# A change to a kernel

A Trainium2 kernel in raw Bass. Each change is traced through the code before it is run; then its result is given, and at the end why.

## The inputs

From the reference program:

~~~python
D_MODEL = 1024
BATCH = 1
SEQ = 512
DEPTH = 1
DEC_BATCH = 8
DEC_SEQ = 1
PAST_LEN = 4096
PAGE_SIZE = 128
HEAD_SIZE = 64
C_RWKV = D_MODEL // 2
N_RWKV_HEADS = C_RWKV // HEAD_SIZE
D_DECAY_LORA = 64
D_ICLR_LORA = 64
D_GATE_LORA = 128
GN_EPS = 64e-5
C_CONV = D_MODEL // 2
CONV_WIDTH = 31
N_MEM = 256
N_XHEADS = 4
XHEAD_DIM = D_MODEL // N_XHEADS
D_FF = -(-8 * D_MODEL // (3 * 256)) * 256
W_RWKV = 3 * C_RWKV + D_DECAY_LORA + D_ICLR_LORA + D_GATE_LORA
W_IN = W_RWKV + 2 * C_CONV + 2 * D_MODEL
NORM_EPS = 1e-6
LN_EPS = 1e-5
kernel_name = "rwkv7_conformer_gated_hybrid_step"
~~~

The reference program's inputs, by name, type and shape:

~~~text
x_prompt: float32 [1, 512, 1024]
x_sample: float32 [8, 1, 1024]
mem_prompt: float32 [1, 256, 1024]
state_rwkv: float32 [1, 8, 8, 64, 64]
state_shift: float32 [1, 8, 1792]
state_conv: float32 [1, 8, 30, 512]
cache_mem_k: float32 [1, 8, 256, 4, 256]
cache_mem_v: float32 [1, 8, 256, 4, 256]
w_in: float32 [1, 1024, 4864]
tshift_mu: float32 [1, 1792]
decay_w0: float32 [1, 512]
decay_w2: float32 [1, 64, 512]
iclr_a0: float32 [1, 512]
iclr_a2: float32 [1, 64, 512]
gate_g2: float32 [1, 128, 512]
k_k: float32 [1, 512]
k_a: float32 [1, 512]
r_k: float32 [1, 8, 64]
lnx_g: float32 [1, 512]
lnx_b: float32 [1, 512]
w_out_rwkv: float32 [1, 512, 1024]
glu_b: float32 [1, 1024]
conv_w: float32 [1, 31, 512]
conv_b: float32 [1, 512]
conv_ln_g: float32 [1, 512]
conv_ln_b: float32 [1, 512]
w_pw: float32 [1, 512, 1024]
b_pw: float32 [1, 1024]
merge_gate_b: float32 [1, 2048]
w_out: float32 [1, 1024, 1024]
g_mix_pre: float32 [1, 1024]
g_mix_post: float32 [1, 1024]
g_mem: float32 [1, 1024]
w_q: float32 [1, 1024, 1024]
w_k: float32 [1, 1024, 1024]
w_v: float32 [1, 1024, 1024]
w_o_x: float32 [1, 1024, 1024]
g_x_pre: float32 [1, 1024]
g_x_post: float32 [1, 1024]
g_ffn_pre: float32 [1, 1024]
g_ffn_post: float32 [1, 1024]
w_gate_up: float32 [1, 1024, 5632]
w_down: float32 [1, 2816, 1024]
~~~

## The kernel

This version passes the check below. Parts that the changes do not touch are left out, as marked.

~~~python
import concourse.bass as bass
from concourse import mybir
F32 = mybir.dt.float32
F32R = mybir.dt.float32r
ALU = mybir.AluOpType
ACT = mybir.ActivationFunctionType
AX = mybir.AxisListType
P = 128
D = 1024
KT = D // P
T = 512
B = 8
NT = T + B
HALF = NT // 2
C = 512
NP = C // P
HS = 64
NC = T // HS
# ... lines 19 to 38 left out
B_MIX = 54
B_OUT = 70
B_Q = 78
B_O = 86
B_UP = 94
B_DOWN = 138
N_BLOCKS = B_DOWN + 3 * KT
DOWN_KT = (8, 8, 6)
# ... lines 47 to 53 stand in the diff
N_STEPS = len(STEPS)
def emptied(engine, pair, upto):
    per_pair = sum(engine in e for _, _, e in STEPS)
    return pair * per_pair + sum(engine in e for _, _, e in STEPS[:upto])
def hybrid_step_kernel(nc, A, O):
# ... lines 59 to 63 left out
    def buf(name, shape, dt=F32):
        size = 4
        for n in shape[1:]:
            size *= n
        t = nc.alloc_sbuf_tensor_at(name, shape, dt, offset=cursor[0])
        cursor[0] += (size + 31) // 32 * 32
        assert cursor[0] <= nc.sbuf_usable_end, (name, cursor[0])
        return t
    ident = buf("ident", [P, P])
    stack_id = buf("stack_id", [P, HS])
    head_ones = buf("head_ones", [P, P])
    head_mean = buf("head_mean", [P, P])
# ... lines 76 to 83 left out
    w_raw = buf("w_raw", [P, RAW_SLOTS, KT, P])
    w_hi = buf("w_hi", [P, 2, KT, P], F32R)
    w_lo = buf("w_lo", [P, 2, KT, P], F32R)
    h_hi = buf("h_hi", [P, KT, NT], F32R)
    h_lo = buf("h_lo", [P, KT, NT], F32R)
# ... lines 89 to 114 left out
    tmp2 = buf("tmp2", [P, NT])
    kh = buf("kh", [P, NT])
    glu_sig = rs
    glu = buf("glu", [P, TAPS - 1 + NT])
    ar = buf("ar", [P, NC, 2, HS])
# ... lines 120 to 127 stand in the diff
    wg = buf("wg", [P, NC, 2 * HS])
    h_add = buf("h_add", [P, NC, HS])
    s_all = buf("s_all", [P, NC + 1, HS])
    pair_end = cursor[0]
    cursor[0] = shared
    x_tok = buf("x_tok", [P, T // P, D])
    xs_tok = buf("xs_tok", [B, D])
    x_fm = buf("x_fm", [P, KT, NT])
# ... lines 136 to 170 left out
    x_res = buf("x_res", [P, KT, NT])
# ... lines 172 to 205 left out
    ps = nc.alloc_psum_tensor("ps", [P, 8, 512], F32)
    def sem(name):
        return nc.alloc_semaphore(name)
# ... lines 209 to 215 stand in the diff
    x_taken_v, x_taken_a = sem("x_taken_v"), sem("x_taken_a")
    pair_consts, lora_landed = sem("pair_consts"), sem("lora_landed")
    norm_squares, norm_stats, norm_rsqrt = sem("norm_squares"), sem("norm_stats"), sem("norm_rsqrt")
    norm_scaled, norm_hi, norm_lo = sem("norm_scaled"), sem("norm_hi"), sem("norm_lo")
    class Norm:
        squares, stats, rsqrt, scaled, hi, lo = (norm_squares, norm_stats, norm_rsqrt, norm_scaled, norm_hi, norm_lo)
        def __init__(self, turn):
            self.turn, self.tiles = turn, KT * turn
    n_mix, n_mem, n_x, n_ffn = Norm(0), Norm(1), Norm(2), Norm(3)
    act_chain, dve_chain = sem("act_chain"), sem("dve_chain")
    counts = {"a": 0, "v": 0}
    def link_a(ins, n=1):
# ... lines 228 to 239 left out
    step_mm, step_v, step_a = sem("step_mm"), sem("step_v"), sem("step_a")
    def prm_col(name, i):
        at = 0
# ... lines 243 to 252 left out
    def dense(pe, b, s, x_hi, x_lo, kts=KT, k0=0, x0=0, width=HALF, parts=2, first=True, last=True,
              taken=None, x_ready=None, more=0):
        pe.wait_ge(w_lo_ready, b + 1 + more)
        if taken is not None:
            pe.wait_ge(out_taken[s], taken)
        for k in range(k0, k0 + kts):
            if x_ready is not None:
                pe.wait_ge(x_ready[0], x_ready[1] + k + 1)
            for n, (w, x) in enumerate(((w_hi, x_hi), (w_hi, x_lo), (w_lo, x_hi))):
                for a in range(parts):
                    mm = nc.tensor.matmul(ps[:, 2 * s + a, 0:width], w[:, b % 2, k, :],
                                          x[:, x0 + k, a * width:(a + 1) * width],
                                          start=(first and k == 0 and n == 0),
                                          stop=(last and k == block_kts(b) - 1 and n == 2))
        if k0 + kts == block_kts(b):
            mm.then_inc(block_done, 1)
    def block_kts(b):
        if B_MIX <= b < B_OUT:
            return KT // 2
        return DOWN_KT[(b - B_DOWN) % 3] if b >= B_DOWN else KT
    def split_hi(b, more=0, more4=0):
# ... lines 274 to 280 stand in the diff
            for a in range(parts):
                mm = nc.tensor.matmul(ps[:, 6 + a, 0:width], mean[:, :], src(k)[:, a * width:(a + 1) * width],
                                      start=(k == 0), stop=(k == tiles - 1))
            if k == tiles - 1:
                mm.then_inc(norm.stats, 1)
    def act_rsqrt(norm, out, src, eps_col):
        nc.scalar.wait_ge(norm.stats, norm.turn + 1)
        link_a(nc.scalar.activation(out, src, ACT.Ln, bias=eps_col))
        nc.scalar.activation(out, out, ACT.Exp, scale=-0.5).then_inc(norm.rsqrt, 1)
    def act_split(norm, src, hi, tiles=KT):
        for k in range(tiles):
            nc.scalar.wait_ge(norm.scaled, norm.tiles + k + 1)
            nc.scalar.activation(hi[:, k], src[:, k], ACT.Copy).then_inc(norm.hi, 1)
    def dve_scale_split(norm, x, scale, gain, tmp, lo, hi, tiles=KT):
        nc.vector.wait_ge(norm.rsqrt, norm.turn + 1)
        for k in range(tiles + 1):
# ... lines 297 to 299 left out
            if k:
                nc.vector.wait_ge(norm.hi, norm.tiles + k)
                nc.vector.tensor_tensor(lo[:, k - 1], tmp[:, k - 1], hi[:, k - 1].bitcast(F32), ALU.subtract
                                        ).then_inc(norm.lo, 1)
# ... lines 304 to 316 left out
    class Post:
        squares, added, stats, rsqrt, x_ready = post_squares, post_added, post_stats_mm, post_rsqrt, post_x_ready
        def __init__(self, turn, taken):
            self.turn, self.tiles, self.taken = turn, KT * turn, taken
    p_mix, p_x, p_ffn = Post(0, B_Q // 2), Post(1, B_UP // 2), Post(2, (B_DOWN + KT) // 2)
# ... lines 322 to 337 left out
    vec_turned, weighed, win_landed, win_turned = sem("vec_turned"), sem("weighed"), sem("win_landed"), sem("win_turned")
    x2_landed, x2_taken_a, x2_taken_v, x2_turned = sem("x2_landed"), sem("x2_taken_a"), sem("x2_taken_v"), sem("x2_turned")
    y_landed, y_ready, y_turn_a, y_turn_v = sem("y_landed"), sem("y_ready"), sem("y_turn_a"), sem("y_turn_v")
# ... lines 341 to 347 stand in the diff
        @block.sync
        def _(sp):
            def load(b, src, more=0, kts=KT):
                if not (isinstance(b, int) and b < RAW_SLOTS):
                    sp.wait_ge(w_lo_ready, b - RAW_SLOTS + 1 + more)
                sp.dma_start(w_raw[:, b % RAW_SLOTS, 0:kts], src).then_inc(w_landed[b % RAW_SLOTS], 16)
            for b in range(B_GB):
                load(b, w_in_v[:, :, in_column(b):in_column(b) + P])
            with sp.Fori(0, KT // 4) as i:
# ... lines 357 to 362 left out
            with sp.Fori(0, KT // 2) as i:
                for u in range(4):
                    name = ("w_pw", "w_out_rwkv")[u % 2]
                    load(B_MIX + u, weight_view(name)[:, :, bass.ds(i * (2 * P) + P * (u // 2), P)],
                         more=4 * i, kts=KT // 2)
# ... lines 368 to 412 left out
            with sp.Fori(0, KT // 4) as i:
                for u in range(12):
                    kts, k0 = DOWN_KT[u % 3], sum(DOWN_KT[:u % 3])
                    load(B_DOWN + u, weight_view("w_down")[:, k0:k0 + kts, bass.ds(i * (4 * P) + P * (u // 3), P)],
                         more=12 * i, kts=kts)
            for j in range(4):
                (sp.wait_ge(y_turn_a, j // 2 + 1) if j % 2 == 0 else sp.wait_ge(y_turn_v, j // 2 + 1))
                sp.dma_start(y_prompt[0, P * j:P * j + P, :], y_tok[:, j]).then_inc(stored, 16)
            sp.wait_ge(y_turn_a, 3)
            sp.dma_start(y_sample[:, 0, :], ys_tok[:, :]).then_inc(stored, 16)
            sp.wait_ge(stored, 5 * 16)
            sp.wait_ge(state_stored, 6 * 16)
            sp.wait_ge(mem_stored, 32)
# ... lines 426 to 442 stand in the diff
                pool.affine_select(out=t[:, 0:HS], in_=t[:, 0:HS], compare_op=ALU.is_gt, fill=0.0, base=HS,
                                   pattern=[[0, HS]], channel_multiplier=-1).then_inc(consts_made, 1)
                pool.affine_select(out=t[:, HS:P], in_=t[:, HS:P], compare_op=ALU.is_ge, fill=0.0, base=-HS,
# ... lines 446 to 452 stand in the diff
                                   pattern=[[1, HS]], channel_multiplier=-1).then_inc(consts_made, 1)
                pool.affine_select(out=mask_t[r, 0, :], in_=mask_t[r, 0, :], compare_op=ALU.is_gt, fill=0.0, base=0,
# ... lines 455 to 467 stand in the diff
            def turn_rows(rows, extra, bank_of, landed, waits, done):
                for j in range(KT + 1):
                    waits(j)
                    if j == 0:
                        pe.wait_ge(landed, 32)
                    if j < KT:
                        for t in range(T // P):
                            mm = tr(ps[:, bank_of(j), P * t:P * t + P], rows[:, t, P * j:P * j + P], ident[:, :])
                    else:
                        for k in range(KT):
                            mm = tr(ps[:, bank_of(j), B * k:B * k + B], extra[:, P * k:P * k + P], ident[0:B, 0:B])
                    mm.then_inc(done, 1)
            def x_waits(taken_a, taken_v):
                def waits(j):
# ... lines 482 to 488 stand in the diff
            mm.then_inc(prm_turned, 1)
            pe.wait_ge(shift_landed, 16)
# ... lines 491 to 497 stand in the diff
            def small(out, lhsT, rhs, start=True, stop=True):
                return nc.tensor.matmul(out, lhsT, rhs, start=start, stop=stop)
            def lora_product(bank, w, x):
                for a in range(2):
                    mm = small(ps[:, bank + a, 0:HALF], w, x[:, a * HALF:(a + 1) * HALF])
                mm.then_inc(lora_mm, 1)
            def step(p, k):
                name, q, _ = STEPS[k]
# ... lines 506 to 508 left out
                else:
                    upto = k - 1 if k < N_LOCKSTEP else min(k, N_STEPS - 2)
                    pe.wait_ge(step_v, emptied("v", p, upto))
                    pe.wait_ge(step_a, emptied("a", p, upto))
                base = 4 + 2 * q if k < N_LOCKSTEP else 0
                if name == "chain":
                    bank, c = (4, 6)[q % 2], q
# ... lines 516 to 520 left out
                for j in range(4):
                    c = 4 * q + j
                    for h in range(2):
                        r = slice(HS * h, HS * h + HS)
                        wide = ps[r, base, 2 * HS * j:2 * HS * (j + 1)]
                        one = ps[r, base, HS * j:HS * (j + 1)]
                        if name == "gram_b":
                            mm = small(wide, bi[r, c, 0, :], ar[r, c, :, :])
                        elif name == "gram_k":
                            mm = small(wide, kt_fm[r, c, :], ar[r, c, :, :])
                        elif name == "gram_a":
                            mm = small(wide, ar[r, c, 0, :], bi[r, c, :, :])
                        elif name == "tok_kv":
                            small(wide[:, 0:HS], kh_fm[r, c, :], stack_id[r, :])
                            mm = small(wide[:, HS:2 * HS], xs[r, 2, HS * c:HS * (c + 1)], stack_id[r, :])
                        elif name == "tok_b":
                            mm = small(one, bh_fm[r, c, :], stack_id[r, :])
# ... lines 538 to 560 stand in the diff
            for p in range(NP):
                b0, cols = first_block(p), slice(P * p, P * p + P)
                if p:
                    pe.wait_ge(step_v, emptied("v", p, 0))
                    pe.wait_ge(step_a, emptied("a", p, 0))
                lora_product(4, lora_w[0:HS, cols], lora[0:HS, 0, :])
                lora_product(6, lora_w[HS:P, cols], lora[HS:P, 0, :])
                dense(pe, b0, b0 % 2, h_hi, h_lo, taken=b0 // 2)
# ... lines 569 to 582 left out
                for n in range(NC - 1):
                    step(p, N_LOCKSTEP + n)
                    take = parts[len(parts) * n // (NC - 1):len(parts) * (n + 1) // (NC - 1)]
# ... lines 586 to 593 left out
            pe.wait_ge(step_a, emptied("a", NP, 0))
            pe.wait_ge(step_v, emptied("v", NP, 0))
# ... lines 596 to 617 left out
            for j in range(2):
                if j == 1:
                    pe.wait_ge(n_mem.rsqrt, n_mem.turn + 1)
# ... lines 621 to 680 left out
            pe.wait_ge(out_taken[1], B_MIX // 2)
            pe.wait_ge(out_taken[0], B_MIX // 2)
            pe.wait_ge(gn_rsqrt, NP)
            for src, which in ((kt, 0), (v_fm, 1)):
                if which:
                    pe.wait_ge(k_tok_ready, 1)
                for m in range(2):
                    for k in range(KT):
                        at = KT * m + k
# ... lines 690 to 698 left out
            def post_stats(post):
                pe.wait_ge(post.added, post.tiles + KT)
# ... lines 701 to 703 left out
            def next_stats(post, norm):
                pe.wait_ge(post.rsqrt, post.turn + 1)
                pe_stats(norm, lambda k: y_buf[:, k], model_mean, KT)
            for m in range(KT):
                b = B_OUT + m
                dense(pe, b, b % 2, h_hi, h_lo, taken=b // 2, x_ready=(mixed_lo, 0) if m == 0 else None)
                if m == 3:
                    pe.wait_ge(v_tok_ready, 1)
                    turn_rows(x_tok2, xs_tok2, lambda j: 4 + j % 4, x2_landed, x_waits(x2_taken_a, x2_taken_v),
# ... lines 713 to 724 left out
            pe.wait_ge(n_x.rsqrt, n_x.turn + 1)
# ... lines 726 to 781 left out
            for m in range(KT):
                b = B_O + m
                dense(pe, b, b % 2, h_hi, h_lo, taken=b // 2)
                if m == 0:
                    for j in range(N_SHIFT):
                        mm = tr(ps[0:1 + B, 4 + j // 4, P * (j % 4):P * (j % 4) + P], p_last[:, j, :], ident[:, :])
                    mm.then_inc(state_turned, 1)
                if m == 1:
                    pe.wait_ge(shift_taken, 1)
                    for c in range(NP):
                        tr(ps[0:TAPS - 1, 4, P * c:P * c + P], glu_last[:, c, :], ident[:, :])
                        tr(ps[0:B, 5, P * c:P * c + P], glu_s[:, c, :], ident[:, :])
                        mm = tr(ps[0:HS, 6, P * c:P * c + P], s_final[:, c, :], ident[:, :])
                    mm.then_inc(state_turned, 1)
# ... lines 796 to 806 stand in the diff
                    b, o = B_DOWN + u, B_DOWN + u // 3
# ... lines 808 to 824 stand in the diff
            act.dma_start(x_tok[:, :, :], A["x_prompt"][0].rearrange("(t p) d -> p t d", p=P)).then_inc(x_landed, 16)
            act.dma_start(xs_tok[:, :], A["x_sample"][:, 0, :]).then_inc(x_landed, 16)
            at = 0
            for name, rows in VECTORS:
# ... lines 829 to 831 left out
                act.dma_start(p_rows[at:at + rows, 1, :], src).then_inc(prm_landed, 16)
                at += rows
            assert at == P
            act.dma_start(p_rows[0:N_SHIFT, 2, :], A["tshift_mu"][0].rearrange("(r p) -> r p", p=P)
                          ).then_inc(prm_landed, 16)
            act.dma_start(p_rows[0:TAPS * NP, 0, :], A["conv_w"][0].rearrange("t (c p) -> (t c) p", p=P)
# ... lines 838 to 843 stand in the diff
            act.wait_ge(x_turned, KT + 1)
            go(x_fm[:, :, T:NT], ps[:, 0, 0:KT * B].rearrange("p (k b) -> p k b", b=B), ACT.Copy).then_inc(x_taken_a, 1)
            act.wait_ge(x_taken_a, KT // 2 + 1)
# ... lines 847 to 853 stand in the diff
            act.dma_start(lora_w[0:HS, :], A["decay_w2"][0]).then_inc(lora_landed, 16)
            act.dma_start(lora_w[HS:P, :], A["iclr_a2"][0]).then_inc(lora_landed, 16)
            act.dma_start(gate_w[:, :], A["gate_g2"][0]).then_inc(lora_landed, 16)
            act.wait_ge(pair_consts, 1)
            act.wait_ge(prm_ready, 1)
            def tile_out(b, j, tile):
                act.wait_ge(block_done, b + 1)
                go(two(p_ext[:, j, 1:1 + NT]), out_view(b % 2), ACT.Copy).then_inc(out_taken[b % 2], 1)
# ... lines 862 to 868 stand in the diff
                if b == 2:
                    go(lora[0:HS, 0], lora[0:HS, 0], ACT.Tanh).then_inc(lora_ready, 1)
                    go(lora[:, 1], lora[:, 1], ACT.Sigmoid).then_inc(lora_ready, 1)
            def gate_out(b, dst, col):
                act.wait_ge(block_done, b + 1)
                go(two(dst), out_view(b % 2), ACT.Sigmoid, bias=col).then_inc(out_taken[b % 2], 1)
            def step_out(p, k):
                name, q, engines = STEPS[k]
# ... lines 877 to 879 left out
                cs, base = slice(4 * q, 4 * q + 4), 4 + 2 * q
                wide = ps[:, base, :].rearrange("p (c n) -> p c n", c=4)
                one = ps[:, base, 0:4 * HS].rearrange("p (c n) -> p c n", c=4)
# ... lines 883 to 895 stand in the diff
                    ins = go(h_add[:, cs, :], one, ACT.Copy)
                elif name == "y":
                    ins = go(y_fm[:, p, 4 * HS * q:4 * HS * (q + 1)], ps[:, 5 + 2 * q, 0:4 * HS], ACT.Copy)
                ins.then_inc(step_a, 1)
            for p in range(NP):
                b0 = first_block(p)
# ... lines 902 to 911 left out
                go(two(g_fm[:, p]), ps[:, 4:6, 0:HALF], ACT.Copy).then_inc(lora_taken, 1)
# ... lines 913 to 915 left out
                act.wait_ge(out_taken[b0 % 2], b0 // 2 + 1)
# ... lines 917 to 944 left out
            act.wait_ge(step_v, emptied("v", NP, 0))
            act.wait_ge(step_a, emptied("a", NP, 0))
# ... lines 947 to 955 left out
            go(mem_fm[:, :, :], ps[:, 4:8, :].rearrange("p b (k n) -> p (b k) n", k=2), ACT.Copy).then_inc(mem_taken, 1)
# ... lines 957 to 962 left out
            go(vt1[:, :, :], ps[0:B, 4:8, :], ACT.Copy).then_inc(vec_taken, 1)
# ... lines 964 to 968 left out
            go(vt2[:, :, :], ps[0:B, 4:6, :], ACT.Copy).then_inc(vec_taken, 1)
# ... lines 970 to 993 left out
            act.wait_ge(n_mem.lo, n_mem.tiles + KT)
            link_a(go(two(rs[:, :]), ps[:, 6:8, 0:HALF], ACT.Ln, bias=eps[:, 2:3]))
            go(rs[:, :], rs[:, :], ACT.Exp, scale=-0.5).then_inc(ln_rsqrt, 1)
            def key_out(m):
                b = B_K + m
                act.wait_ge(block_done, b + 1)
                go(kt[:, m], ps[:, 2 * (b % 2), 0:MEM], ACT.Copy).then_inc(out_taken[b % 2], 1)
# ... lines 1001 to 1006 left out
            for c in range(NP):
                go(h_hi[:, c], conv_y[:, c], ACT.Copy).then_inc(conv_hi, 1)
# ... lines 1009 to 1042 left out
            for j in range(NP):
                act.wait_ge(rwkv_made, j + 1)
                go(h_hi[:, NP + j], y_fm[:, j], ACT.Copy).then_inc(rwkv_hi, 1)
            key_out(7)
            with act.Fori(0, KT // 4) as i:
                for u in range(4):
                    b = B_V + u
                    split_hi(b + 1, more=4 * i, more4=i)
                    act.wait_ge(block_done, b + 1 + 4 * i)
                    go(v_fm[:, bass.ds(4 * i + u, 1)], ps[:, 2 * (b % 2), 0:MEM], ACT.Copy).then_inc(out_taken[b % 2], 1)
            act.wait_ge(ss_stored, 16)
            act.wait_ge(mem_back, 1)
            go(k_tok[:, :, :].rearrange("p m d -> p (m d)"), ps[:, 4:8, :].rearrange("p b n -> p (b n)"), ACT.Copy
# ... lines 1056 to 1064 stand in the diff
            for m in range(KT):
                act.wait_ge(merged, m + 1)
                go(h_hi[:, m], gate_b[:, m], ACT.Copy).then_inc(mixed_hi, 1)
# ... lines 1068 to 1070 left out
            def post_square(post, o, done, m):
                act.wait_ge(block_done, done)
                if m >= 2:
                    act.wait_ge(post.added, post.tiles + m - 1)
                go(two(sq_tmp[:, m % 2]), out_view(o % 2), ACT.Square).then_inc(post.squares, 1)
            def x_squares(post, norm):
                for k in range(KT):
                    act.wait_ge(post.x_ready, post.tiles + k + 1)
                    go(y_buf[:, k], x_res[:, k], ACT.Square).then_inc(norm.squares, 1)
# ... lines 1080 to 1102 left out
            go(q_tok[:, :], ps[0:B, 0:2, :].rearrange("p a n -> p (a n)"), ACT.Copy).then_inc(q_taken, 1)
# ... lines 1104 to 1111 left out
            def take_prob_t(h):
# ... lines 1113 to 1115 left out
                go(prob_t[:, :, :], ps[:, 0:2, :], ACT.Copy).then_inc(prob_t_ready, 1)
            def o_high(h):
                act.wait_ge(weighed, h + 1)
                go(h_hi[:, 2 * h:2 * h + 2, 0:T], ps[:, 2:4, :], ACT.Copy).then_inc(o_hi, 1)
# ... lines 1120 to 1134 left out
            for m in range(KT):
                split_hi(B_O + m + 1)
                if m == 1:
                    act.wait_ge(state_turned, 1)
                    go(shift_out[:, :, :], ps[0:1 + B, 4:8, :].rearrange("p b (j n) -> p (b j) n", n=P)[:, 0:N_SHIFT],
                       ACT.Copy).then_inc(shift_taken, 1)
# ... lines 1141 to 1171 left out
            for m in range(KT):
# ... lines 1173 to 1175 left out
                post_square(p_ffn, B_DOWN + m, B_DOWN + 3 * m + 3, m)
            act_rsqrt(p_ffn, two(rs[:, :]), ps[:, 6:8, 0:HALF], eps[:, 0:1])
            for j in (0, 2):
                act.wait_ge(y_turns, j + 1)
                go(y_tok[:, j].rearrange("p (a n) -> p a n", a=2), ps[:, 2 * j:2 * j + 2, :], ACT.Copy).then_inc(y_turn_a, 1)
            act.wait_ge(y_turns, 5)
            go(ys_tok[:, :].rearrange("p (a n) -> p a n", a=2), ps[0:B, 0:2, :], ACT.Copy).then_inc(y_turn_a, 1)
        @block.vector
# ... lines 1184 to 1196 stand in the diff
            dve_scale_split(n_mix, x_fm, rs[:, :], "g_mix_pre", h_fm, h_lo, h_hi)
            dve.wait_ge(n_mix.lo, n_mix.tiles + KT)
            dve.wait_ge(shift_turned, 1)
            dve.wait_ge(consts_made, N_CONSTS)
# ... lines 1201 to 1222 left out
            def step_out(p, k):
# ... lines 1224 to 1227 left out
                if name == "chain":
                    tt(s_all[:, q + 1, :], ps[:, (4, 6)[q % 2], 0:HS], h_add[:, q, :], ALU.add).then_inc(step_v, 1)
                    return
                cs, base = slice(4 * q, 4 * q + 4), 4 + 2 * q
                wide = ps[:, base, :].rearrange("p (c n) -> p c n", c=4)
# ... lines 1233 to 1242 stand in the diff
                        c = 4 * q + j
                        last = e_dec[:, HS * c + HS - 1:HS * c + HS]
                        ins = stt(wg[:, c, HS:2 * HS], stack_id[:, :], last, wide[:, j, HS:2 * HS], ALU.mult, ALU.add)
                ins.then_inc(step_v, 1)
            def chunks(ap):
                return ap.rearrange("p (c t) -> p c t", t=HS)
            for p in range(NP):
                b0 = first_block(p)
# ... lines 1251 to 1257 left out
                tt(sig[:, 0:T], cum[:, :], sig[:, 0:T], ALU.subtract).then_inc(cum_ready, 1)
# ... lines 1259 to 1262 left out
                stt(tmp2[:, :], r, prm_col("r_k", p), kh[:, :], ALU.mult, ALU.mult).then_inc(rk_ready, 1)
# ... lines 1264 to 1267 left out
                link_v(tt(tmp1[:, :], kkn[:, :], iclr[:, :], ALU.mult))
                dve.wait_ge(lora_mm, 5 * p + 5)
                tt(two(bonus[:, p]), ps[:, 4:6, 0:HALF], two(v), ALU.mult).then_inc(bonus_taken, 1)
                dve.wait_ge(decays_ready, p + 1)
                stt(ar[:, :, 0, :], chunks(kkn[:, 0:T]), -1.0, chunks(sig[:, 0:T]), ALU.mult, ALU.mult)
                tt(ar[:, :, 1, :], chunks(xs[:, 0, 0:T]), chunks(e_dec[:, :]), ALU.mult)
                tt(bi[:, :, 0, :], chunks(tmp1[:, 0:T]), chunks(cum[:, :]), ALU.mult)
# ... lines 1275 to 1281 stand in the diff
                V.tensor_copy(s_vec[:, 3, p, :], tmp1[:, T:NT])
                V.tensor_copy(s_vec[:, 5, p, :], xs[:, 2, T:NT]).then_inc(fm_ready, 1)
                dve.wait_ge(block_done, b0 + 2)
                dve.wait_ge(out_taken[b0 % 2], b0 // 2 + 1)
                stt(two(glu[:, TAPS - 1:TAPS - 1 + NT]), out_view((b0 + 1) % 2), prm_col("glu_b", p), two(glu_sig[:, :]),
                    ALU.add, ALU.mult).then_inc(out_taken[(b0 + 1) % 2], 1)
                dve.wait_ge(out_taken[(b0 + 1) % 2], (b0 + 1) // 2 + 1)
                V.tensor_copy(glu_last[:, p, :], glu[:, T:T + TAPS - 1])
                link_v(V.tensor_copy(glu_s[:, p, :], glu[:, T + TAPS - 1:]))
                V.tensor_copy(eps_copy[:, :], eps[:, :]).then_inc(val_taken, 1)
# ... lines 1292 to 1298 stand in the diff
                assert tap == TAPS
                for n in range(N_LOCKSTEP, N_STEPS):
                    step_out(p, n)
                dve.wait_ge(step_v, emptied("v", p, N_STEPS))
                link_v(V.tensor_copy(s_final[:, p, :], s_all[:, NC, :]))
# ... lines 1304 to 1318 left out
            dve.wait_ge(n_mem.lo, n_mem.tiles + KT)
# ... lines 1320 to 1332 left out
            V.tensor_reduce(vs_y[:, :], ss_tmp[:, :, :], AX.X, ALU.add).then_inc(ys_made, 1)
            dve.wait_ge(ln_mean, 1)
            for c in range(NP):
                tt(two(conv_y[:, c]), two(conv_y[:, c]), ps[:, 4:6, 0:HALF], ALU.subtract).then_inc(ln_centred, 1)
# ... lines 1337 to 1341 left out
            for c in range(NP):
                dve.wait_ge(conv_hi, c + 1)
                tt(h_lo[:, c], conv_y[:, c], h_hi[:, c].bitcast(F32), ALU.subtract).then_inc(conv_lo, 1)
# ... lines 1345 to 1352 left out
            def gn_scale(j):
# ... lines 1354 to 1358 left out
                tt(y_fm[:, j], y_fm[:, j], g_fm[:, j], ALU.mult).then_inc(rwkv_made, 1)
# ... lines 1360 to 1367 left out
            for j in range(NP):
                dve.wait_ge(rwkv_hi, j + 1)
                tt(h_lo[:, NP + j], y_fm[:, j], h_hi[:, NP + j].bitcast(F32), ALU.subtract).then_inc(rwkv_lo, 1)
# ... lines 1371 to 1374 left out
            with dve.Fori(0, KT // 2) as i:
                for j in range(2):
                    ga = gate_a[:, bass.ds(2 * i + j, 1)].rearrange("p o (a b) -> p (o a) b", a=2)
                    gb = gate_b[:, bass.ds(2 * i + j, 1)].rearrange("p o (a b) -> p (o a) b", a=2)
                    m_no, taken = B_MIX + 2 * j, B_MIX // 2 + j + 1
# ... lines 1380 to 1383 left out
                    tt(ga, out_view(1), ga, ALU.mult).then_inc(out_taken[1], 1)
                    dve.wait_ge(out_taken[0], taken + 2 * i)
                    dve.wait_ge(out_taken[1], taken + 2 * i)
                    tt(gb, ga, gb, ALU.add).then_inc(merged, 1)
            dve.wait_ge(merged, KT)
            for m in range(KT):
                dve.wait_ge(mixed_hi, m + 1)
                tt(h_lo[:, m], gate_b[:, m], h_hi[:, m].bitcast(F32), ALU.subtract).then_inc(mixed_lo, 1)
            def post_take(post, o, m):
                dve.wait_ge(post.squares, post.tiles + m + 1)
                V.tensor_copy(two(y_buf[:, m]), out_view(o % 2)).then_inc(out_taken[o % 2], 1)
                if m:
                    dve.wait_ge(post.added, post.tiles + m)
# ... lines 1397 to 1400 left out
            def post_add(post, gain):
                dve.wait_ge(post.rsqrt, post.turn + 1)
                dve.wait_ge(out_taken[0], post.taken)
                dve.wait_ge(out_taken[1], post.taken)
                for k in range(KT):
                    link_v(stt(y_buf[:, k], y_buf[:, k], prm_col(gain, k), rs[:, :], ALU.mult, ALU.mult))
                    tt(x_res[:, k], x_res[:, k], y_buf[:, k], ALU.add).then_inc(post.x_ready, 1)
            for m in range(KT):
                post_take(p_mix, B_OUT + m, m)
                if m == 3:
                    for j in range(1, KT, 2):
                        dve.wait_ge(x2_turned, j + 1)
                        V.tensor_copy(x_res[:, j, 0:T], ps[:, 4 + j % 4, :]).then_inc(x2_taken_v, 1)
# ... lines 1414 to 1416 left out
            dve.wait_ge(p_mix.x_ready, p_mix.tiles + KT)
# ... lines 1418 to 1490 left out
            dve.wait_ge(p_x.x_ready, p_x.tiles + KT)
            dve_scale_split(n_ffn, x_res, rs[:, :], "g_ffn_pre", y_buf, h_lo, h_hi)
            with dve.Fori(0, FT // 2) as i:
                for j in range(2):
# ... lines 1495 to 1499 left out
                    tt(two(f_tmp[:, j]), out_view(1), two(silu[:, :]), ALU.mult).then_inc(out_taken[1], 1)
                    dve.wait_ge(out_taken[1], B_UP // 2 + j + 1 + 2 * i)
                    dve.wait_ge(f_hi_ready, 2 * i + j + 1)
                    at = bass.ds(2 * i + j, 1)
                    tt(f_lo[:, at].rearrange("p o n -> p (o n)"), f_tmp[:, j],
                       f_hi[:, at].rearrange("p o n -> p (o n)").bitcast(F32), ALU.subtract).then_inc(f_lo_ready, 1)
# ... lines 1506 to 1508 left out
            for j in (1, 3):
                dve.wait_ge(y_turns, j + 1)
# ... lines 1511 to 1530 left out
~~~

## The check

Each version is built for the chip and then run in the instruction-level simulator with its race detector on. The run must end, and the outputs must be finite and agree with the reference within bounds. A version can fail by a data race, a semaphore race, a deadlock, NaN or inf, wrong values, a read of memory that it has not written, or a refusal by the build. The simulator fills memory that was never written with NaN and refuses most reads of bytes that still belong to an earlier tile.

## Change 1, to the kernel above

~~~diff
--- before.py
+++ after.py
@@ -47,7 +47,7 @@
 RAW_SLOTS = 4
 STEP_ENGINES = [("gram_b", "v"), ("gram_k", "v"), ("gram_a", "v"), ("tok_kv", "a"), ("tok_b", "a"), ("akv", "a"),
                 ("dbl0", "va"), ("dbl1", "va"), ("dbl2", "va"), ("dbl3", "va"), ("dbl4", "va"), ("dbl5", "v"),
-                ("pw", "v"), ("h", "a")]
+                ("apply", "a"), ("pw", "v"), ("h", "a")]
 STEPS = [(name, q, e) for name, e in STEP_ENGINES for q in range(2)]
 N_LOCKSTEP = len(STEPS)
 STEPS += [("chain", c, "v") for c in range(1, NC)] + [("y", q, "a") for q in range(2)]
@@ -120,8 +120,8 @@
     bi = buf("bi", [P, NC, 2, HS])
     kt_fm = buf("kt_fm", [P, NC, HS])
     bh_fm = buf("bh_fm", [P, NC, HS])
-    kh_fm = buf("kh_fm", [P, NC, HS])
-    g1 = buf("g1", [P, NC, 3 * HS])
+    kh_fm = tmp2[:, 0:T].rearrange("p (c n) -> p c n", n=HS)
+    g1 = buf("g1", [P, NC, 4 * HS])
     g2 = buf("g2", [P, NC, 2 * HS])
     axb = buf("axb", [P, NC, 3 * HS])
     kv_tok = buf("kv_tok", [P, NC, 2 * HS])
@@ -209,7 +209,7 @@
     w_landed = [sem(f"w_landed{i}") for i in range(RAW_SLOTS)]
     w_hi_ready, w_lo_ready, block_done = sem("w_hi_ready"), sem("w_lo_ready"), sem("block_done")
     out_taken = [sem("out_taken0"), sem("out_taken1")]
-    consts_made = sem("consts_made")
+    ident_made, consts_made = sem("ident_made"), sem("consts_made")
     x_landed, prm_landed, shift_landed = sem("x_landed"), sem("prm_landed"), sem("shift_landed")
     prm_turned, shift_turned, x_turned = sem("prm_turned"), sem("shift_turned"), sem("x_turned")
     prm_ready, xs_turned, xs_taken = sem("prm_ready"), sem("xs_turned"), sem("xs_taken")
@@ -274,7 +274,8 @@
         nc.scalar.wait_ge(w_landed[b % RAW_SLOTS], 16 * (b // RAW_SLOTS + 1) + 16 * more4)
         if b >= 2:
             nc.scalar.wait_ge(block_done, b - 1 + more)
-        nc.scalar.activation(w_hi[:, b % 2], w_raw[:, b % RAW_SLOTS], ACT.Copy).then_inc(w_hi_ready, 1)
+        kts = block_kts(b)
+        nc.scalar.activation(w_hi[:, b % 2, 0:kts], w_raw[:, b % RAW_SLOTS, 0:kts], ACT.Copy).then_inc(w_hi_ready, 1)
     def pe_stats(norm, src, mean, tiles, width=HALF, parts=2):
         for k in range(tiles):
             nc.tensor.wait_ge(norm.squares, norm.tiles + k + 1)
@@ -341,7 +342,7 @@
     y_turned, y_turns, ys_made, ys_stored = sem("y_turned"), sem("y_turns"), sem("ys_made"), sem("ys_stored")
     cache_landed = [sem(f"cache_landed{i}") for i in range(CACHE_SLOTS)]
     q_landed = [sem("q_landed0"), sem("q_landed1")]
-    N_CONSTS = 25
+    N_CONSTS = 23
     def ln_buf(j):
         return (ln_tmp, ln_mu)[j % 2][:, :]
     with nc.Block() as block:
@@ -426,17 +427,19 @@
             sp.wait_ge(ss_stored, 16)
         @block.gpsimd
         def _(pool):
-            for t, v in ((ident, 0.0), (stack_id, 0.0), (head_ones, 1.0), (head_mean, 1.0 / HS),
+            pool.memset(ident[:], 0.0).then_inc(ident_made, 1)
+            pool.wait_ge(ident_made, 1)
+            pool.affine_select(out=ident[:, :], in_=ident[:, :], compare_op=ALU.not_equal, fill=1.0, base=0,
+                               pattern=[[-1, P]], channel_multiplier=1).then_inc(ident_made, 1)
+            for t, v in ((stack_id, 0.0), (head_ones, 1.0), (head_mean, 1.0 / HS),
                          (model_mean, 1.0 / D), (conv_mean, 1.0 / C), (mask_s, 1.0), (mask_t, 1.0)):
                 pool.memset(t[:], v).then_inc(consts_made, 1)
             for j, v in enumerate((NORM_EPS, GN_EPS, LN_EPS, LN_HALF)):
                 pool.memset(eps[:, j:j + 1], v).then_inc(consts_made, 1)
-            pool.wait_ge(consts_made, 12)
-            pool.affine_select(out=ident[:, :], in_=ident[:, :], compare_op=ALU.not_equal, fill=1.0, base=0,
-                               pattern=[[-1, P]], channel_multiplier=1).then_inc(consts_made, 1)
+            pool.wait_ge(consts_made, 11)
             pool.affine_select(out=stack_id[:, :], in_=stack_id[:, :], compare_op=ALU.not_equal, fill=1.0, base=0,
                                pattern=[[-1, HS]], channel_multiplier=1).then_inc(consts_made, 1)
-            pool.wait_ge(consts_made, 14)
+            pool.wait_ge(consts_made, 12)
             pool.affine_select(out=stack_id[:, :], in_=stack_id[:, :], compare_op=ALU.not_equal, fill=1.0, base=-HS,
                                pattern=[[-1, HS]], channel_multiplier=1).then_inc(consts_made, 1)
             for t in (head_ones, head_mean):
@@ -446,7 +449,7 @@
                                    pattern=[[0, HS]], channel_multiplier=1).then_inc(consts_made, 1)
             for h in range(2):
                 r = slice(HS * h, HS * h + HS)
-                pool.wait_ge(consts_made, 19 + 3 * h)
+                pool.wait_ge(consts_made, 17 + 3 * h)
                 pool.affine_select(out=mask_s[r, 0, :], in_=mask_s[r, 0, :], compare_op=ALU.is_gt, fill=0.0, base=0,
                                    pattern=[[1, HS]], channel_multiplier=-1).then_inc(consts_made, 1)
                 pool.affine_select(out=mask_s[r, 1, :], in_=mask_s[r, 1, :], compare_op=ALU.is_ge, fill=0.0, base=0,
@@ -455,13 +458,16 @@
                                    pattern=[[-1, HS]], channel_multiplier=1).then_inc(consts_made, 1)
             def split_lo(b, more=0):
                 pool.wait_ge(w_hi_ready, b + 1 + more)
-                pool.tensor_tensor(w_lo[:, b % 2], w_raw[:, b % RAW_SLOTS], w_hi[:, b % 2].bitcast(F32),
+                kts = block_kts(b)
+                pool.tensor_tensor(w_lo[:, b % 2, 0:kts], w_raw[:, b % RAW_SLOTS, 0:kts], w_hi[:, b % 2, 0:kts].bitcast(F32),
                                    ALU.subtract).then_inc(w_lo_ready, 1)
+            pool.wait_ge(consts_made, N_CONSTS)
             split_lo(0)
             split_lo(1)
-            with pool.Fori(0, (N_BLOCKS - 2) // RAW_SLOTS) as i:
-                for u in range(RAW_SLOTS):
-                    split_lo(2 + u, more=RAW_SLOTS * i)
+            for b0, end, u_step in ((2, B_MIX, 4), (B_MIX, B_OUT, 4), (B_OUT, B_DOWN, 4), (B_DOWN, N_BLOCKS, 12)):
+                with pool.Fori(0, (end - b0) // u_step) as i:
+                    for u in range(u_step):
+                        split_lo(b0 + u, more=u_step * i)
         @block.tensor
         def _(pe):
             tr = nc.tensor.transpose
@@ -482,7 +488,8 @@
                     if j >= 4:
                         pe.wait_ge(taken_a if j % 2 == 0 else taken_v, (j - 4) // 2 + 1)
                 return waits
-            pe.wait_ge(consts_made, N_CONSTS)
+            pe.wait_ge(ident_made, 2)
+            turn_rows(x_tok, xs_tok, lambda j: j % 4, x_landed, x_waits(x_taken_a, x_taken_v), x_turned)
             pe.wait_ge(prm_landed, 16 * (len(VECTORS) + 2))
             for j, n in enumerate((TAPS * NP, P, N_SHIFT)):
                 mm = tr(ps[:, 4, P * j:P * j + n], p_rows[0:n, j, :], ident[0:n, 0:n])
@@ -491,7 +498,7 @@
             for j in range(N_SHIFT):
                 mm = tr(ps[:, 5, B * j:B * j + B], shift_rows[:, P * j:P * j + P], ident[0:B, 0:B])
             mm.then_inc(shift_turned, 1)
-            turn_rows(x_tok, xs_tok, lambda j: j % 4, x_landed, x_waits(x_taken_a, x_taken_v), x_turned)
+            pe.wait_ge(consts_made, N_CONSTS)
             pe_stats(n_mix, lambda k: h_fm[:, k], model_mean, KT)
             for b in range(5):
                 dense(pe, b, b % 2, h_hi, h_lo, taken=b // 2 if b >= 2 else None, x_ready=(n_mix.lo, n_mix.tiles) if b == 0 else None)
@@ -538,23 +545,26 @@
                         elif name == "akv":
                             mm = small(one, g2[r, c, 0:HS], kv_tok[r, c, HS:2 * HS])
                         elif name == "dbl5":
+                            mm = small(wide[:, 0:HS], axb[r, c, 0:HS], g1[r, c, 0:HS])
+                        elif name.startswith("dbl"):
+                            if name == "dbl0":
+                                small(wide[:, HS:2 * HS], axb[r, c, 0:HS], g1[r, c, HS:2 * HS])
+                            else:
+                                small(wide, axb[r, c, 0:HS], g1[r, c, 0:2 * HS])
+                            mm = small(ps[r, base + 1, HS * j:HS * (j + 1)], g1[r, c, HS:2 * HS], axb[r, c, 0:HS])
+                        elif name == "apply":
                             mm = small(wide, g1[r, c, 0:HS], axb[r, c, HS:3 * HS])
-                        elif name.startswith("dbl"):
-                            small(wide, g1[r, c, 0:HS], axb[r, c, HS:3 * HS])
-                            other = ps[r, base + 1, 2 * HS * j:2 * HS * (j + 1)]
-                            small(other[:, 0:HS], g1[r, c, 0:HS], axb[r, c, 0:HS])
-                            mm = small(other[:, HS:2 * HS], axb[r, c, 0:HS], g1[r, c, 0:HS])
                         elif name == "pw":
-                            mm = small(wide, axb[r, c, HS:2 * HS], g1[r, c, HS:3 * HS])
+                            mm = small(wide, axb[r, c, HS:2 * HS], g1[r, c, 2 * HS:4 * HS])
                         elif name == "h":
-                            small(one, g1[r, c, 2 * HS:3 * HS], axb[r, c, 2 * HS:3 * HS], stop=False)
+                            small(one, g1[r, c, 3 * HS:4 * HS], axb[r, c, 2 * HS:3 * HS], stop=False)
                             mm = small(one, kv_tok[r, c, 0:HS], kv_tok[r, c, HS:2 * HS], start=False)
                         elif name == "y":
                             out = ps[r, 5 + 2 * q, HS * j:HS * (j + 1)]
                             if c:
                                 small(out, s_all[r, c, :], wg[r, c, 0:HS], stop=False)
                             small(out, kv_tok[r, c, HS:2 * HS], g2[r, c, HS:2 * HS], start=(c == 0), stop=False)
-                            mm = small(out, axb[r, c, 2 * HS:3 * HS], g1[r, c, HS:2 * HS], start=False)
+                            mm = small(out, axb[r, c, 2 * HS:3 * HS], g1[r, c, 2 * HS:3 * HS], start=False)
                 mm.then_inc(step_mm, 1)
             pe.wait_ge(lora_landed, 48)
             pe.wait_ge(lora_ready, 2)
@@ -796,11 +806,11 @@
             pe.wait_ge(state_taken, 1)
             post_stats(p_x)
             next_stats(p_x, n_ffn)
-            pe.wait_ge(n_ffn.lo, n_ffn.tiles + KT)
             with pe.Fori(0, FT // 2) as i:
                 for u in range(4):
                     b = B_UP + u
-                    dense(pe, b, b % 2, h_hi, h_lo, taken=b // 2 + 2 * i, more=4 * i)
+                    dense(pe, b, b % 2, h_hi, h_lo, taken=b // 2 + 2 * i, more=4 * i,
+                          x_ready=(n_ffn.lo, n_ffn.tiles) if u == 0 else None)
             pe.wait_ge(f_lo_ready, FT)
             with pe.Fori(0, KT // 4) as i:
                 for u in range(12):
@@ -808,17 +818,18 @@
                     dense(pe, b, o % 2, f_hi, f_lo, kts=DOWN_KT[u % 3], x0=sum(DOWN_KT[:u % 3]), first=(u % 3 == 0),
                           last=(u % 3 == 2), taken=o // 2 + 2 * i if u % 3 == 0 else None, more=12 * i)
             post_stats(p_ffn)
-            pe.wait_ge(p_ffn.x_ready, p_ffn.tiles + KT)
-            for j in range(T // P + 1):
-                for k in range(KT):
-                    if j < T // P:
-                        bank = 2 * j + k // 4
-                        mm = tr(ps[:, bank, P * (k % 4):P * (k % 4) + P], x_res[:, k, P * j:P * j + P], ident[:, :])
-                    else:
-                        if k == 0:
-                            pe.wait_ge(y_turn_a, 1)
-                        mm = tr(ps[0:B, k // 4, P * (k % 4):P * (k % 4) + P], x_res[:, k, T:NT], ident[:, :])
-                mm.then_inc(y_turns, 1)
+            pe.wait_ge(p_ffn.rsqrt, p_ffn.turn + 1)
+            for k in range(KT):
+                pe.wait_ge(p_ffn.x_ready, p_ffn.tiles + k + 1)
+                for j in range(T // P):
+                    mm = tr(ps[:, 2 * j + k // 4, P * (k % 4):P * (k % 4) + P], x_res[:, k, P * j:P * j + P],
+                            ident[:, :])
+                    if k == KT - 1:
+                        mm.then_inc(y_turns, 1)
+            pe.wait_ge(y_turn_a, 1)
+            for k in range(KT):
+                mm = tr(ps[0:B, k // 4, P * (k % 4):P * (k % 4) + P], x_res[:, k, T:NT], ident[:, :])
+            mm.then_inc(y_turns, 1)
         @block.scalar
         def _(act):
             go = nc.scalar.activation
@@ -838,6 +849,8 @@
                           ).then_inc(prm_landed, 16)
             act.dma_start(shift_rows[:, :], A["state_shift"][0]).then_inc(shift_landed, 16)
             act.dma_start(o_conv_s[0][:, 0:TAPS - 2, :], A["state_conv"][0][:, 1:TAPS - 1, :]).then_inc(state_stored, 16)
+            split_hi(0)
+            split_hi(1)
             for j in range(0, KT, 2):
                 act.wait_ge(x_turned, j + 1)
                 go(x_fm[:, j, 0:T], ps[:, j % 4, :], ACT.Copy).then_inc(x_taken_a, 1)
@@ -847,7 +860,6 @@
             act.wait_ge(x_taken_v, KT // 2)
             for k in range(KT):
                 go(h_fm[:, k], x_fm[:, k], ACT.Square).then_inc(n_mix.squares, 1)
-            split_hi(0)
             act_rsqrt(n_mix, two(rs[:, :]), ps[:, 6:8, 0:HALF], eps[:, 0:1])
             act_split(n_mix, h_fm, h_hi)
             act.wait_ge(n_mix.lo, n_mix.tiles + KT)
@@ -862,7 +874,8 @@
                 act.wait_ge(out_taken[b % 2], b // 2 + 1)
                 go(p_last[:, tile, :], p_ext[:, j, T:1 + NT], ACT.Copy).then_inc(tile_ready, 1)
             for b in range(5):
-                split_hi(b + 1)
+                if b:
+                    split_hi(b + 1)
                 if b == 2:
                     act.wait_ge(lora_in, 1)
                 tile_out(b, (0, 1, 0, 1, 2)[b], (12, 13, 0, 4, 8)[b])
@@ -883,13 +896,13 @@
                 if name == "tok_kv":
                     ins = go(kv_tok[:, cs, :], wide, ACT.Copy)
                 elif name == "tok_b":
-                    ins = go(g1[:, cs, 2 * HS:3 * HS], one, ACT.Copy)
+                    ins = go(g1[:, cs, 3 * HS:4 * HS], one, ACT.Copy)
                 elif name == "akv":
                     ins = go(axb[:, cs, 2 * HS:3 * HS], one, ACT.Copy)
                 elif name.startswith("dbl"):
-                    other = ps[:, base + 1, :].rearrange("p (c n) -> p c n", c=4)
-                    go(axb[:, cs, 0:HS], other[:, :, 0:HS], ACT.Copy)
-                    ins = go(g1[:, cs, 0:HS], other[:, :, HS:2 * HS], ACT.Copy)
+                    ins = go(axb[:, cs, 0:HS], ps[:, base + 1, 0:4 * HS].rearrange("p (c n) -> p c n", c=4), ACT.Copy)
+                elif name == "apply":
+                    ins = go(axb[:, cs, HS:3 * HS], wide, ACT.Copy)
                 elif name == "h":
                     if q == 0:
                         go(s_all[:, 1, :], ps[:, base, 0:HS], ACT.Copy)
@@ -1056,9 +1069,11 @@
                ).then_inc(k_tok_ready, 1)
             act.wait_ge(k_tok_ready, 1)
             act.dma_start(o_memk[0, 0].rearrange("(m p) h d -> p m (h d)", p=P), k_tok[:, :, :]).then_inc(mem_stored, 16)
-            with act.Fori(0, KT // 2) as i:
+            with act.Fori(0, KT // 2 - 1) as i:
                 for u in range(4):
                     split_hi(B_MIX + 1 + u, more=4 * i, more4=i)
+            for b in range(B_OUT - 3, B_OUT + 1):
+                split_hi(b)
             act.wait_ge(v_tok_ready, 1)
             act.dma_start(o_memv[0, 0].rearrange("(m p) h d -> p m (h d)", p=P), v_tok[:, :, :]).then_inc(mem_stored, 16)
             act.wait_ge(block_done, B_OUT)
@@ -1184,13 +1199,13 @@
         def _(dve):
             V = nc.vector
             stt, tt, ts = V.scalar_tensor_tensor, V.tensor_tensor, V.tensor_scalar
+            for j in range(1, KT, 2):
+                dve.wait_ge(x_turned, j + 1)
+                V.tensor_copy(x_fm[:, j, 0:T], ps[:, j % 4, :]).then_inc(x_taken_v, 1)
             dve.wait_ge(prm_turned, 1)
             V.tensor_copy(prm[:, 0, 0:TAPS * NP], ps[:, 4, 0:TAPS * NP])
             V.tensor_copy(prm[:, 1, :], ps[:, 4, P:2 * P])
             V.tensor_copy(prm[:, 2, 0:N_SHIFT], ps[:, 4, 2 * P:2 * P + N_SHIFT]).then_inc(prm_ready, 1)
-            for j in range(1, KT, 2):
-                dve.wait_ge(x_turned, j + 1)
-                V.tensor_copy(x_fm[:, j, 0:T], ps[:, j % 4, :]).then_inc(x_taken_v, 1)
             dve.wait_ge(prm_ready, 1)
             dve.wait_ge(x_taken_a, KT // 2 + 1)
             dve.wait_ge(x_taken_v, KT // 2)
@@ -1233,10 +1248,18 @@
                 mask = {"gram_b": mask_s, "gram_k": mask_s, "gram_a": mask_t}.get(name)
                 dst = {"gram_b": g1, "gram_k": g2, "gram_a": axb}.get(name)
                 if mask is not None:
+                    if name == "gram_a":
+                        dve.wait_ge(step_v, emptied("v", p, q + 1))
+                        tt(g1[:, cs, 0:HS], g1[:, cs, HS:2 * HS],
+                           stack_id[:, :].unsqueeze(1).to_broadcast([P, 4, HS]), ALU.add)
                     m = mask[:, :, :].rearrange("p a n -> p (a n)").unsqueeze(1).to_broadcast([P, 4, 2 * HS])
-                    ins = tt(dst[:, cs, 0:2 * HS], wide, m, ALU.mult)
+                    at = HS if name == "gram_b" else 0
+                    ins = tt(dst[:, cs, at:at + 2 * HS], wide, m, ALU.mult)
                 elif name.startswith("dbl"):
-                    ins = tt(axb[:, cs, HS:3 * HS], wide, axb[:, cs, HS:3 * HS], ALU.add)
+                    if name != "dbl0":
+                        ins = tt(g1[:, cs, 0:HS], wide[:, :, 0:HS], g1[:, cs, 0:HS], ALU.add)
+                    if name != "dbl5":
+                        ins = V.tensor_copy(g1[:, cs, HS:2 * HS], wide[:, :, HS:2 * HS])
                 elif name == "pw":
                     tt(wg[:, cs, 0:HS], wide[:, :, 0:HS], ar[:, cs, 1, :], ALU.add)
                     for j in range(4):
@@ -1275,7 +1298,7 @@
                 link_v(tt(kt_fm[:, :, :], chunks(kh[:, 0:T]), chunks(cum[:, :]), ALU.mult))
                 whole = chunks(e_dec[:, :])[:, :, HS - 1:HS].to_broadcast([P, NC, HS])
                 tt(bh_fm[:, :, :], bi[:, :, 0, :], whole, ALU.mult)
-                tt(kh_fm[:, :, :], kt_fm[:, :, :], whole, ALU.mult)
+                tt(kh_fm, kt_fm[:, :, :], whole, ALU.mult)
                 V.tensor_copy(s_vec[:, 0, p, :], xs[:, 0, T:NT])
                 V.tensor_copy(s_vec[:, 1, p, :], kh[:, T:NT])
                 ts(s_vec[:, 2, p, :], kkn[:, T:NT], -1.0, None, ALU.mult)
@@ -1292,7 +1315,7 @@
                 tap = 0
                 for n in range(N_LOCKSTEP):
                     step_out(p, n)
-                    take = 3 if STEPS[n][0] in ("dbl0", "dbl1", "dbl2", "dbl3", "dbl4") else 1 if n == 0 else 0
+                    take = 2 if STEPS[n][0][:3] in ("dbl", "app") or STEPS[n] == ("gram_a", 1, "v") else int(n == 0)
                     for t in range(tap, tap + take):
                         conv_tap(p, t)
                     tap += take
~~~

### Trace

**Step 1, the hunks in order.**
- STEPS: adds ("apply","a") after dbl5.
- Buffers: kh_fm becomes a view of tmp2[:, 0:512]; g1 goes from 3·HS to 4·HS.
- ident_made is new.
- split_hi: 0:kts slices.
- N_CONSTS 25 → 23, with the pool constants reordered.
- split_lo: kts slices, a constants wait, four loops.
- PE start: turn_rows first (banks 0-3), then the prm (bank 4) and shift (bank 5) transposes, then the consts_made wait.
- PE steps: dbl, apply, pw, h and y rewritten over g1/axb.
- FFN up: whole wait on n_ffn.lo becomes per-tile.
- Final transposes: k outermost.
- ACT: split_hi(0), split_hi(1) early; the first loop skips b=0.
- ACT step_out: new columns and "apply".
- ACT mix loop: 3 trips plus four explicit splits.
- DVE: x copies before prm copies.
- DVE step_out: identity sum and doubling.
- kh_fm write; tap schedule.

**Step 2, constants.** Memsets on consts_made are 7 + 4 = 11, matching `wait_ge(consts_made, 11)`. The first stack_id select gives 12, waited; the second gives 13. Four head selects give 17. The masks wait 17, add 3 to reach 20, wait 20 (17+3·1), and end at 23 = N_CONSTS. ident has memset (1), a wait for 1, and select (2); PE waits 2 before its first transpose. eps is first read by ACT in act_rsqrt, after norm.stats, which PE produces only after `wait_ge(consts_made, N_CONSTS)`. That also covers model_mean.

**Step 3, startup order.** Can the moved turn_rows starve? At j=4 PE needs x_taken_a ≥ 1 and at j=5 x_taken_v ≥ 1. ACT reaches its x copies after split_hi(0) and split_hi(1), which wait only on w_landed 16; SP issues loads 0..3 without a wait. DVE now takes j=1,3,5,7 before `wait_ge(prm_turned, 1)`. Had DVE kept its old order there would be a cycle; it did not. Bank 4 is read by DVE while PE writes 5, then 6 and 7: different banks. The first dense waits n_mix.lo, and DVE starts that work after prm_ready, x_taken_a ≥ 5 and x_taken_v ≥ 4, so banks 0-3 are empty. The lora_w DMA follows `act.wait_ge(n_mix.lo, ...)`, hence after the row transposes. Where p_rows and h_fm lie is left out.

**Step 4, weight splits on ACT.** The order is 0, 1, then 2..5 from b=1..4. split_hi(2) waits block_done ≥ 1; dense(0) and dense(1) need w_lo_ready 1 and 2, which pool reaches from the early splits. No cycle.
Mix loop: trips 0..2 cover 55..66, the explicit ones 67..70. For b=67, 16·(67//4+1)=272, equal to the former 16·(55//4+1)+16·3. Block 70 now takes 8 tiles, which a base of 58 would have cut to 4.
Other Fori loops crossing a class: B_V's assignment is left out; if its 8 blocks end at 54, its last split (54) uses the class of 50 and copies 8 tiles, four of them old landed data in slot 2. They are initialized, and dense reads only tiles 0..3. The up loop would reach 138 with 8 tiles, and DOWN_KT[0] is 8.

**Step 5, pool loops.** Trips are 52/4=13, 16/4=4, 68/4=17, 24/12=2: 52+16+68+24=160 blocks, plus 2 makes 162. Every step is a multiple of 4, so the slots b%4 and b%2 hold. Classes: 2..5 give 8, 54..57 give 4, 70..73 give 8, 138..149 give 8,8,6 repeating. w_lo[b%2] reuse is guarded as before: w_hi_ready b+1 follows block_done b-1.

**Step 6, algebra.** gram_b puts M at g1[HS:2HS] and the second product at 2HS:3HS; tok_b goes to 3HS:4HS. gram_a puts A = Mᵀ in axb[0:HS]. S = M + I is formed with stack_id, whose rows 64..127 hold the second identity. dbl0 yields AᵀM = M² and MᵀA = A². dbl1 takes (A²)ᵀ[S, M²] = [M²S, M⁴], and S += M²S. dbl4 adds M¹⁶S and stores M³²; dbl5 adds M³²S, giving 64 terms, enough for a strictly triangular 64×64 matrix. apply computes SᵀX, the full sum of AᵏX, and ACT overwrites axb[HS:3HS]. pw, h and y use columns shifted by HS consistently. dbl0 leaves ps wide[:, 0:HS] unwritten; DVE skips it through `if name != "dbl0"`.

**Step 7, ordering of the new reads.** Is M complete when S reads it on the same engine? The Trainium skill says back-to-back Vector operations do not make a read-after-write safe. The line `dve.wait_ge(step_v, emptied("v", p, q + 1))` waits for p·per_pair + q+1, exactly gram_b of q. For dbl1, S was written at gram_a. For dbl2, q=0, the S writer is dbl1 q=0 at k-2; PE waits upto=k-1, which includes it, before the matmul that DVE's update depends on (its step_mm wait is in left-out lines). In the last lockstep names, pw at k waits apply at k-2 through step_a; h waits pw. The M overwrite and the A overwrite follow the matmul that read them. ACT reads bank 5+2q, DVE bank 4+2q, while PE may write only the other q: no bank conflict. The S add shares gram_a's increment because it precedes it in a FIFO engine.

**Step 8, kh_fm in tmp2.** tmp2 feeds the r_k product. DVE waits `lora_mm, 5 * p + 5` before using that product, and kh_fm is written later. tok_kv reads it after fm_ready. The next pair's DVE writes follow all of this pair's steps. Other uses of tmp2 in left-out lines cannot be checked. Space: 2048 B removed, 2048 B added.

**Step 9, taps.** n=0 gives 1; gram_a q=1 gives 2; twelve dbl and two apply steps give 28. The sum is 31 = TAPS. conv_tap itself is not printed; runs of three consecutive taps existed already, and now a run of six occurs over dbl5 and apply.

**Step 10, FFN up.** Block 94 at u=0 waits n_ffn.lo ≥ tiles+k+1 before tile k. The lo tile is written after norm.hi, so both halves are ready. u=1 follows k=7, so all tiles are complete. Later trips pass at once.

**Step 11, final transposes.** rsqrt frees banks 6 and 7 from ACT's Ln. x_ready k=0 follows post_add's out_taken waits, freeing 0-3. y_turns increments at k=7 for j=0..3 in order; matmuls complete in order, so value j+1 covers banks 2j and 2j+1. The sample transposes reuse banks 0 and 1 after y_turn_a ≥ 1, ACT's copy of j=0, and give 5.

**Step 12, weighing.** No printed line yields a fault. The riskiest new access is DVE's same-engine read of M in g1, closed by the step_v wait; next is the tmp2 alias, closed by the lora_mm wait on the printed lines. Remaining risk lies in left-out uses of tmp2 and in startup buffers. The forecast is a pass.

Verdict before the run: it passes the check (chance of passing: 83 in 100).

### Result

The version passed the check.

## Why change 1 passed

A near version failed with a data race:

~~~text
RaceCondition: Serialization hazard (Pool instruction with Q7 core 0 reading SBUF partitions 64-79 then Pool instruction with Q7 core 4 reading SBUF partitions 64-79): the earlier instruction is Pool instruction #30 and engine Pool is only synchronized with Pool instructions through #27 when the current instruction issues; two Q7 cores both reading, or both writing, the same 16 SBUF partitions at the same time can corrupt data and hang the Pool engine (seen on trn2 hardware). Make the Pool engine wait for the earlier instruction's completion before it issues the current one.
Earlier instruction:
[cut]
~~~

From that version to this one (the hunks that bear on the fault; 2 others are left out):

~~~diff
--- before.py
+++ after.py
@@ -458,11 +459,14 @@
             def split_lo(b, more=0):
                 pool.wait_ge(w_hi_ready, b + 1 + more)
-                pool.tensor_tensor(w_lo[:, b % 2], w_raw[:, b % RAW_SLOTS], w_hi[:, b % 2].bitcast(F32),
+                kts = block_kts(b)
+                pool.tensor_tensor(w_lo[:, b % 2, 0:kts], w_raw[:, b % RAW_SLOTS, 0:kts], w_hi[:, b % 2, 0:kts].bitcast(F32),
                                    ALU.subtract).then_inc(w_lo_ready, 1)
+            pool.wait_ge(consts_made, N_CONSTS)
             split_lo(0)
             split_lo(1)
-            with pool.Fori(0, (N_BLOCKS - 2) // RAW_SLOTS) as i:
-                for u in range(RAW_SLOTS):
-                    split_lo(2 + u, more=RAW_SLOTS * i)
+            for b0, end, u_step in ((2, B_MIX, 4), (B_MIX, B_OUT, 4), (B_OUT, B_DOWN, 4), (B_DOWN, N_BLOCKS, 12)):
+                with pool.Fori(0, (end - b0) // u_step) as i:
+                    for u in range(u_step):
+                        split_lo(b0 + u, more=u_step * i)
         @block.tensor
         def _(pe):
@@ -1194,11 +1200,11 @@
             V = nc.vector
             stt, tt, ts = V.scalar_tensor_tensor, V.tensor_tensor, V.tensor_scalar
+            for j in range(1, KT, 2):
+                dve.wait_ge(x_turned, j + 1)
+                V.tensor_copy(x_fm[:, j, 0:T], ps[:, j % 4, :]).then_inc(x_taken_v, 1)
             dve.wait_ge(prm_turned, 1)
             V.tensor_copy(prm[:, 0, 0:TAPS * NP], ps[:, 4, 0:TAPS * NP])
             V.tensor_copy(prm[:, 1, :], ps[:, 4, P:2 * P])
             V.tensor_copy(prm[:, 2, 0:N_SHIFT], ps[:, 4, 2 * P:2 * P + N_SHIFT]).then_inc(prm_ready, 1)
-            for j in range(1, KT, 2):
-                dve.wait_ge(x_turned, j + 1)
-                V.tensor_copy(x_fm[:, j, 0:T], ps[:, j % 4, :]).then_inc(x_taken_v, 1)
             dve.wait_ge(prm_ready, 1)
             dve.wait_ge(x_taken_a, KT // 2 + 1)
~~~

The place most easily broken is the hand-over on Pool from the constants to `split_lo(0)`. With h=1 the selects run on `mask_s[r, ...]` and `mask_t[r, ...]` with r = 64..127. Their operands start at partition 64, so core 0 reads 64-79. `split_lo` starts at partition 0, so core 4 reads 64-79.

The near version lacked `pool.wait_ge(consts_made, N_CONSTS)`. Its last constants wait, at 17+3·1 = 20, leaves three selects uncovered, which fits the message's #27 and #30. The pair is likely the last `mask_t` select and `split_lo(0)`. `split_lo` waits only on `w_hi_ready`, which the early `split_hi(0)` raises without any constant. The added wait at 23 covers every select that raises `consts_made`, the three with h=1 included. The rule comes from the message; that consecutive Pool instructions are no barrier between cores is in the Trainium skill.

In the passing kernel before the change, PE waited `consts_made, N_CONSTS` before making `x_turned`, and ACT reached `split_hi(0)` only after that.

The moved DVE x copies close a second fault: PE at j=5 needs `x_taken_v` ≥ 1, while the near version's DVE first waited `prm_turned`. That cycle was not reported by any run; the race came first.

On a chip. No chip run of this version is shown, and a pass in the simulator leaves that open.

The trace in hindsight. The forecast was right, but the deciding wait was never examined. Step 1 lists "a constants wait", Step 2 counts `consts_made` to 23 and stops at eps and PE, and Step 5 checks only trips, tiles, slots and the reuse of `w_lo`. No step asks which Q7 cores read partitions 64-79 once `split_hi(0)` moved early. Step 12 names the g1 read as riskiest and passes over this hand-over. Step 3 does find and close the `prm_turned` cycle. Steps 3, 4, 7, 8 and 9 rest partly on left-out lines: the place of p_rows and h_fm, B_V, the step_mm wait, other uses of tmp2, conv_tap. The pass settles those doubts for the simulator only.

To carry over. When a change starts Pool work earlier, list the last Pool instructions whose operands start at another partition and find the wait that covers their completion; also ask which chain through other engines used to give that order.
